# A change to a kernel

A Trainium2 kernel in Tile. Each change is traced through the code before it is run; then its result is given, and at the end why.

## The inputs

From the reference program:

~~~python
D_MODEL = 2048
BATCH = 1
SEQ = 256
DEPTH = 2
CHUNK = 64
Q_BLOCK = 128
N_MIXERS = 2
CONV_WIDTH = 31
N_HEADS = 16
QK_NOPE_DIM = 128
QK_ROPE_DIM = 64
V_HEAD_DIM = 128
Q_LORA_RANK = 512
KV_LORA_RANK = 512
D_FF = 4 * D_MODEL
ROPE_THETA = 10000.0
NORM_EPS = 1e-6
LN_EPS = 1e-5
N_CONV_LAYERS = (DEPTH + 1) // 2
N_MLA_LAYERS = DEPTH // 2
kernel_name = "hybrid_conformer_conv_mla_sqrelu_trunk"
_drawn_inputs = setup_inputs
def setup_inputs(seed: int = 0) -> dict:
    key = jax.random.key(seed)
    ks = iter(jax.random.split(key, 32))
    f32 = jnp.float32
    def dense(shape, fan_in):
        return jax.random.normal(next(ks), shape, f32) * (fan_in ** -0.5)
    def gain(shape):
        return 1.0 + 0.02 * jax.random.normal(next(ks), shape, f32)
    def bias(shape):
        return 0.02 * jax.random.normal(next(ks), shape, f32)
    Nc, Nm, D = N_CONV_LAYERS, N_MLA_LAYERS, D_MODEL
    x = jax.random.normal(next(ks), (BATCH, SEQ, D), f32)
    positions = jnp.broadcast_to(jnp.arange(SEQ, dtype=jnp.int32)[None, :], (BATCH, SEQ))
    return {
        "x": x,
        "positions": positions,
        "norm_mixer_g": gain((DEPTH, D)),
        "norm_mlp_g": gain((DEPTH, D)),
        "conv_w_pw1": dense((Nc, D, 2 * D), D),
        "conv_b_pw1": bias((Nc, 2 * D)),
        "conv_w_dw": dense((Nc, CONV_WIDTH, D), CONV_WIDTH),
        "conv_b_dw": bias((Nc, D)),
        "conv_ln_g": gain((Nc, D)),
        "conv_ln_b": bias((Nc, D)),
        "conv_w_pw2": dense((Nc, D, D), D),
        "conv_b_pw2": bias((Nc, D)),
        "mla_w_in": dense((Nm, D, Q_LORA_RANK + KV_LORA_RANK + QK_ROPE_DIM), D),
        "mla_q_norm_g": gain((Nm, Q_LORA_RANK)),
        "mla_kv_norm_g": gain((Nm, KV_LORA_RANK)),
        "mla_w_q_up": dense((Nm, Q_LORA_RANK, N_HEADS * (QK_NOPE_DIM + QK_ROPE_DIM)), Q_LORA_RANK),
        "mla_w_kv_up": dense((Nm, KV_LORA_RANK, N_HEADS * (QK_NOPE_DIM + V_HEAD_DIM)), KV_LORA_RANK),
        "mla_w_o": dense((Nm, N_HEADS * V_HEAD_DIM, D), N_HEADS * V_HEAD_DIM),
        "mlp_w1": dense((DEPTH, D, D_FF), D),
        "mlp_w2": dense((DEPTH, D_FF, D), D_FF),
        "final_norm_g": gain((D,)),
    }
def setup_inputs(seed=0):
    import zlib
    import numpy as np
    out = dict(_drawn_inputs(seed))
    spreads = {}
    factors = {'norm_mixer_g': 4.019,
     'conv_b_pw1': 4.105,
     'conv_ln_g': 3.94,
     'conv_ln_b': 4.626,
     'conv_b_pw2': 2.671,
     'mla_q_norm_g': 8.0,
     'mla_kv_norm_g': 8.0,
     'final_norm_g': 2.905}
    for name, (base, spread) in spreads.items():
        noise = np.random.default_rng([zlib.crc32(name.encode()), seed]).standard_normal(out[name].shape)
        drawn = base * np.exp(spread * noise) if base else spread * noise
        out[name] = __import__('jax').numpy.asarray(drawn.astype(out[name].dtype))
    for name, factor in factors.items():
        out[name] = (out[name] * factor).astype(out[name].dtype)
    return out
~~~

## The kernel

This version passes the check below. Parts that the changes do not touch are left out, as marked.

~~~python
import math
from contextlib import ExitStack
from fractions import Fraction
import concourse.bass as bass
import concourse.tile as tile
from concourse import mybir
from concourse._compat import with_exitstack
from concourse.masks import make_identity
F32 = mybir.dt.float32
F32R = mybir.dt.float32r
BF16 = mybir.dt.bfloat16
I32 = mybir.dt.int32
AF = mybir.ActivationFunctionType
ALU = mybir.AluOpType
AX = mybir.AxisListType
P = 128
D = 2048
KC = D // P
T = 2
S = T * P
FF = 4 * D
NB = 512
NNB = D // NB
W = 31
PAD = W - 1
H = 16
DN = 128
DR = 64
DV = 128
QR = 512
# ... lines 31 to 39 stand in the diff
WB = 6
LOOK = WB // 2 - 1
LAST_PE = 22
SIDE = 2
LAST_SIDE = (3, 6, 4)
JOIN = 14
LEAD = 7
REST = (16, 18, 22)
LAST_REST = (20, 17, 0)
FILL_AT = (5, 15)
ORDERS = "STSTSTOSTSTSTSTT", "TSTSTSTOSTSTSTST"
N_S, N_G = 9, 2
SEVENS = tuple(((0, 1, 3, 4, 5, 6, 7),) * 3 + (last,) for last in ((0, 2, 4), (0, 2)))
MADE = tuple((range(8),) * 3 + (last,) for last in ((0, 2, 1, 3, 4, 5, 6, 7),) * 2)
LATE_G = ((3, 5, 6, 7), (3, 4, 5, 6, 7))
N_WARM = 14
N_WARM_LN = (8, 26, 14)
EPS = 1e-6
LN_EPS = 1e-5
SCALE = (DN + DR) ** -0.5
NEG = -1.0e30
TWO_PI = 2.0 * math.pi
def two_pi_parts(n, bits=6):
    rest = Fraction("6.283185307179586476925286766559005768394338798750")
    parts, lsb = [], Fraction(1, 8)
# ... lines 65 to 72 left out
def trunk_kernel(
    ctx: ExitStack,
# ... lines 75 to 81 left out
    conv_w_dw: bass.AP,
    conv_b_dw: bass.AP,
    conv_ln_g: bass.AP,
    conv_ln_b: bass.AP,
    conv_w_pw2: bass.AP,
    conv_b_pw2: bass.AP,
    mla_w_in: bass.AP,
    mla_q_norm_g: bass.AP,
    mla_kv_norm_g: bass.AP,
    mla_w_q_up: bass.AP,
    mla_w_kv_up: bass.AP,
    mla_w_o: bass.AP,
    mlp_w1: bass.AP,
    mlp_w2: bass.AP,
    final_norm_g: bass.AP,
    inv_freq: bass.AP,
    out: bass.AP,
):
    nc = tc.nc
    PSUM = bass.MemoryType.PSUM
# ... lines 102 to 108 stand in the diff
        psum_cx[0] = ExitStack()
        psum.clear()
        for kind, n in banks.items():
            psum[kind] = psum_cx[0].enter_context(tc.tile_pool(name=kind + name, bufs=n, space=PSUM, reuse_waits="tile"))
    ctx.callback(lambda: psum_cx[0].close())
    const.tile([P, PAD_CONST], F32, name="pad_const")
    small.tile([P, PAD_SMALL], F32, tag="pad_small", name="pad_small", bufs=1)
    edge = ctx.enter_context(tc.tile_pool(name="edge", bufs=1, side="right"))
    pad_right = edge.tile([P, PAD_RIGHT], F32, name="pad_right")
    nc.gpsimd.memset(pad_right, 0.0)
    uid = [0]
    def nm(s):
        uid[0] += 1
        return f"{s}_{uid[0]}"
    def acc_tile():
        return psum["acc"].tile([P, NB], F32, tag="acc", name=nm("acc"))
    def tr_tile():
        return psum["tr"].tile([P, NB], F32, tag="tr", name=nm("tr")) if "tr" in psum else acc_tile()
    def load(srcs, nj, pool=None):
        shape = [P, nj, sum(src.shape[-1] for src in srcs)]
        if pool is None:
            raw = wpool.tile(shape, F32, tag="raw", name=nm("raw"), bufs=3)
        else:
            raw = pool.tile(shape, F32, tag="more", name=nm("raw"), bufs=1)
        at = 0
        for src in srcs:
            nc.sync.dma_start(raw[:, :, at : at + src.shape[-1]], src)
            at += src.shape[-1]
        return raw
    def split_half(raw, h, eng):
        _, nj, cols = raw.shape
        js = slice(h * nj // 2, (h + 1) * nj // 2)
        hi = wpool.tile([P, nj // 2, cols], F32R, tag="hi", name=nm("hi"), bufs=WB)
        lo = wpool.tile([P, nj // 2, cols], F32R, tag="lo", name=nm("lo"), bufs=WB)
        nc.scalar.activation(hi, raw[:, js, :], AF.Copy)
        eng.tensor_tensor(lo, raw[:, js, :], hi.bitcast(F32), op=ALU.subtract)
        return hi, lo
    def split(raw, eng):
        half = raw.shape[1] // 2
        parts = [split_half(raw, h, eng) for h in range(2)]
        def at_j(j):
            hi, lo = parts[j // half]
            return hi[:, j % half, :], lo[:, j % half, :]
        return at_j
    def load_split(srcs, nj):
        return split(load(srcs, nj), nc.vector)
    def rows(w, k0, nk, c0, n):
        return w[k0 * P : (k0 + nk) * P, c0 : c0 + n].rearrange(
            "(j p) n -> p j n", p=P
        )
    def mm3(ps, sh, sl, mh, ml, start, stop):
        nc.tensor.matmul(ps, sh, mh, start=start, stop=False)
        nc.tensor.matmul(ps, sl, mh, start=False, stop=False)
        nc.tensor.matmul(ps, sh, ml, start=False, stop=stop)
    def hi_part(ps, hi, scale=1.0):
        nc.scalar.activation(hi, ps, AF.Copy, scale=scale)
    def lo_part(ps, hi, lo, scale=None):
        if scale is None:
            nc.vector.tensor_tensor(lo, ps, hi.bitcast(F32), op=ALU.subtract)
        else:
            nc.vector.scalar_tensor_tensor(
                out=lo, in0=ps, scalar=scale, in1=hi.bitcast(F32), op0=ALU.mult, op1=ALU.subtract
# ... lines 171 to 177 stand in the diff
        nc.vector.reciprocal(y, t)
        nc.vector.scalar_tensor_tensor(out=t, in0=y, scalar=-0.5, in1=y, op0=ALU.mult, op1=ALU.mult)
        nc.vector.tensor_tensor(t, t, v, op=ALU.mult)
        nc.vector.scalar_tensor_tensor(out=y, in0=t, scalar=1.5, in1=y, op0=ALU.add, op1=ALU.mult)
        return y
    def warm(fn):
        w = small.tile([P, 1], F32, tag="warm", name=nm("warm"))
        nc.scalar.activation(w, ident[:, 0:1], fn)
    def keep_warm(src, n):
        pt = acc_tile()
        for i in range(n):
            nc.tensor.transpose(pt[:, i % 4 * P : (i % 4 + 1) * P], src, ident)
    def rms_rstd(ssq, n_parts, dim, name):
        ms = small.tile([P, T], F32, tag=f"ms{name}", name=nm("ms"))
        if n_parts > 1:
            nc.vector.tensor_reduce(ms, ssq, axis=AX.X, op=ALU.add)
            nc.vector.tensor_scalar(ms, ms, scalar1=1.0 / dim, scalar2=None, op0=ALU.mult)
        else:
            nc.vector.tensor_scalar(ms, ssq[:, :, 0], scalar1=1.0 / dim, scalar2=None, op0=ALU.mult)
        return rsqrt(ms, T, EPS, name)
    def to_T(src, k0, hi, lo, gain, pt=None):
        pt = pt if pt is not None else tr_tile()
        for j in range(2):
            for t in range(T):
                nc.tensor.transpose(
                    pt[:, j * S + t * P : j * S + (t + 1) * P],
# ... lines 204 to 206 left out
        ps = [pt[:, j * S : (j + 1) * S] for j in range(2)]
        for j in range(2):
            hi_part(ps[j], hi(k0 + j), gain[:, k0 + j : k0 + j + 1])
        for j in range(2):
            lo_part(ps[j], hi(k0 + j), lo(k0 + j), gain[:, k0 + j : k0 + j + 1])
    repool("c", acc=4, tr=1, sum=3)
    xs = main.tile([P, T, D], F32, name="xs")
    for h in range(2):
        for t in range(T):
            (nc.sync, nc.scalar)[t].dma_start(
                xs[:, t, h * (D // 2) : (h + 1) * (D // 2)],
                x[0, t * P : (t + 1) * P, h * (D // 2) : (h + 1) * (D // 2)],
            )
    vec_rows = [(norm_mixer_g, 2 * KC), (norm_mlp_g, 2 * KC), (conv_b_pw1, 2 * KC), (conv_b_dw, KC)]
    vec_rows2 = [(conv_ln_g, KC), (conv_ln_b, KC), (mla_q_norm_g, QR // P), (mla_kv_norm_g, KR // P)]
    ident = const.tile([P, P], F32, name="ident")
    make_identity(nc, ident)
    def stage_rows(pool, srcs, queue):
        stage = pool.tile([P, P], F32, tag="stage", name=nm("stage"), bufs=6)
        at = 0
        for v, r in srcs:
# ... lines 228 to 245 stand in the diff
        xt_cx[0] = ExitStack()
        return xt_cx[0].enter_context(tc.tile_pool(name=name, bufs=bufs, side="right", reuse_waits="tile"))
    ctx.callback(lambda: xt_cx[0].close())
    def open_xt(name):
        pool = right_pool(name, 1)
        xt[:] = [
            pool.tile([P, KC // NNB, 2 * S], F32R, name=nm("xt")) for _ in range(NNB)
        ]
    xhl = lambda k: xt[k // 4][:, k % 4, :]
    xh = lambda k: xhl(k)[:, :S]
    xl = lambda k: xhl(k)[:, S:]
    open_xt("xt0")
    spare = []
    xh_kt = lambda k, t: xh(k)[:, t * P : (t + 1) * P]
    xl_kt = lambda k, t: xl(k)[:, t * P : (t + 1) * P]
    def residual_stage(last, gain, r_scale=None):
        ssq = small.tile([P, T, NNB], F32, tag="ssq", name=nm("ssq")) if last else None
        def add(n, ps, t):
            sl = slice(n * NB, (n + 1) * NB)
            if r_scale is None:
                nc.vector.tensor_tensor(xs[:, t, sl], ps[t], xs[:, t, sl], op=ALU.add)
            else:
                nc.vector.scalar_tensor_tensor(
                    out=xs[:, t, sl], in0=ps[t], scalar=r_scale[:, t : t + 1], in1=xs[:, t, sl],
                    op0=ALU.mult, op1=ALU.add,
                )
        def prepare(n, only=None):
            sl = slice(n * NB, (n + 1) * NB)
            if last:
                if gain is not None:
                    for j in range(2):
                        to_T(xs, 4 * n + 2 * j, xh, xl, gain)
                for t in range(T) if only is None else [only]:
                    nc.scalar.activation(spare[-1](), xs[:, t, sl], AF.Square, accum_out=ssq[:, t, n : n + 1])
        return ssq, add, prepare
    def product_A(w, k_lo, nk, hi, lo, add, prepare, blocks=range(NNB), due=(), finish=None, before=None):
        due = list(due)
        for n in blocks:
            ps = [acc_tile() for _ in range(T)]
            n_end = 3 if finish is not None and n == blocks[-1] else 0
            wjs = []
            def products(u, t):
                for j in range(4):
                    k = 4 * u + j
                    mm3(ps[t], hi(k, t), lo(k, t), *wjs[u](j), k == 0, k == nk - 1)
            for u in range(nk // 4):
                wjs.append(load_split([rows(w, k_lo + 4 * u, 4, n * NB, NB)], 4))
                if u < nk // 4 - n_end:
                    for j in range(4):
                        k = 4 * u + j
                        for t in range(T):
                            mm3(ps[t], hi(k, t), lo(k, t), *wjs[u](j), k == 0, k == nk - 1)
                while due:
                    prepare(due.pop(0))
                if u == 0 and n_end:
                    before()
            if n_end:
                for t in range(T):
                    for u in range(nk // 4 - n_end, nk // 4):
                        products(u, t)
                    add(n, ps, t)
                    prepare(n, t)
                    finish(t)
            else:
                for t in range(T):
                    add(n, ps, t)
                due.append(n)
        while due:
            prepare(due.pop(0))
    NPAIR = FF // P // PARTS // 2
    A11, A22, A12, S3, S1, S2, S4 = range(7)
    class Unit:
        def __init__(self, src, nj, chunks):
            self.src, self.nj, self.chunks = src, nj, chunks
# ... lines 320 to 327 stand in the diff
    def stream(chunks, todo, blocked, pool):
        units = list(dict.fromkeys(unit for unit, _ in chunks))
        raws, parts, homes = {}, {}, {}
        def start(home):
            if len(raws) < len(units):
                unit = units[len(raws)]
                homes[unit] = home
                raws[unit] = load([unit.src], unit.nj, home)
        done = [0]
        def next_step():
            if todo and (todo[0] not in blocked or blocked[todo[0]]()):
                todo.pop(0)()
        def prep():
            n = done[0]
            if n == len(chunks):
                return
            done[0] += 1
            unit, c = chunks[n]
            unit.chunks[c].prep(raws[unit], parts.setdefault(unit, {}))
            if done[0] < len(chunks):
# ... lines 348 to 351 left out
            if c == unit.last_read:
                start(homes[unit])
        for home in (None, None, None, pool):
            start(home)
        for n, (unit, c) in enumerate(chunks):
            chunk = unit.chunks[c]
            while done[0] < min(n + WB, len(chunks)):
                for _ in range(2 if len(todo) > 4 else 1):
                    next_step()
                prep()
            if done[0] == len(chunks):
                for fn in todo[: 2 if n < len(chunks) - 1 else None]:
                    todo.remove(fn)
                    fn()
            chunk.run(parts[unit])
            if chunk.now is not None:
                chunk.now()
            todo += chunk.after
        while todo:
            todo.pop(0)()
    def mlp(layer, ssq, next_gain, finish=None, before=None, last_w1=None):
        w1, w2 = mlp_w1[layer], mlp_w2[layer]
        r2 = small.tile([P, T], F32, tag="r2", name=nm("r2"))
        made_stage, pre, first_tiles, blocked, n_s, sums_left = [], [], {}, {}, [0], []
        def u_tile():
            return first_tiles.pop("u", None) or mp.tile([P, 2, 2 * S], F32, tag="U", name=nm("U"), bufs=2)
        def f_tile():
            return first_tiles.pop("f", None) or mp.tile([P, 8, P], F32, tag="W", name=nm("W"), bufs=1)
        def up_units(hs, q, p, extra):
            sevens = SEVENS[layer][q]
            held = {}
            large = p in sevens or (q == PARTS - 1 and p in LATE_G[layer])
            def up_unit(b):
# ... lines 385 to 391 stand in the diff
                            ps.append(acc_tile())
                        wh, wl = parts.pop(h)
                        for low in (h, 1 - h):
                            for j in range(8):
                                k = 8 * h + j
                                if low:
                                    nc.tensor.matmul(ps[0][:, :S], wl[:, j, :], xh(k), start=False, stop=False)
                                else:
                                    nc.tensor.matmul(ps[0], wh[:, j, :], xhl(k), start=k == 0, stop=k == KC - 1)
                    def out():
                        if b == 0:
                            held["u"] = u_tile()
                        nc.scalar.activation(held["u"][:, b, :], ps[0], AF.Copy)
                    if h == 0:
                        return Chunk(prep, run)
                    return Chunk(prep, run, [add, lambda: None, square, forms, part] + extra if b == 1 else [], now=out)
                unit = Unit(rows(w1, 0, KC, ((q * NPAIR + p) * 2 + b) * P, P), KC, [chunk(h) for h in range(2)])
                unit.last_read = 1
                return unit
# ... lines 411 to 413 left out
            def square():
# ... lines 415 to 417 left out
                if p in sevens:
                    held["f"] = f = f_tile()
                    nc.scalar.activation(f[:, 0:4, :].rearrange("p (b t) n -> p b (t n)", b=2), v, AF.Square)
                    held["src"], shape, tag, n = f[:, 1:8, :], [P, 7, P], "s", N_S
                else:
                    nc.scalar.activation(v, v, AF.Square)
                    held["src"], shape = v, [P, 2, S]
                    tag, n = ("s", N_S) if large else ("g", N_G)
                held["hl"] = [mp.tile(shape, F32R, tag=tag + c, name=nm(tag + c), bufs=n) for c in "hl"]
# ... lines 427 to 440 left out
        def down_units(hs, q, n2, held, final):
# ... lines 442 to 444 left out
            last = q == PARTS - 1
            if last and not made_stage:
                made_stage.append(residual_stage(True, next_gain, r2))
            nssq, _, prepare = made_stage[0] if last else (None, None, None)
# ... lines 449 to 452 left out
            tail = last and n2 == NNB // 2 - 1 and finish is not None
            kept, kept_uv = [], []
            def xs_add(n, src, t):
                sl = slice(n * NB, (n + 1) * NB)
                nc.vector.scalar_tensor_tensor(
                    out=xs[:, t, sl], in0=src, scalar=r2[:, t : t + 1], in1=xs[:, t, sl], op0=ALU.mult, op1=ALU.add
# ... lines 459 to 464 left out
            def plain(p, k, part, n, t):
                gh, gl = (a[:, k, t * P : (t + 1) * P] for a in hs[p])
                bs = n - na
                mm(outs[t, n], gh, gl, part[0][:, bs, :], part[1][:, bs, :], (last or (t, n) == (0, na)) and p == last_plain and k == 1)
# ... lines 469 to 484 left out
            def end():
                if not last:
# ... lines 487 to 506 left out
            def plain_unit(p):
                def chunk(k):
                    def prep(raw, parts):
                        parts[k] = hi_lo(2)
# ... lines 511 to 521 left out
                    if p == NPAIR - 2 and last and n2 == NNB // 2 - 1:
# ... lines 523 to 527 left out
            def seven_unit(p):
# ... lines 529 to 531 left out
                def run(names):
                    def fn(parts):
                        for name, f, key, i in names:
                            part = parts[key]
                            mm(name, *gh_gl(f), part[0][:, i, :], part[1][:, i, :],
                               closing and (not last or name in ("P1", "Q5", "Q6", "Q7")))
                    return fn
                def close_one():
                    sums_left.append(n2)
                    kept_uv.append(mp.tile([P, 2, NB], F32, tag="W", name=nm("W"), bufs=1))
# ... lines 542 to 545 left out
                def close_four():
                    while todo and last:
                        todo.pop(0)()
                    first, *others = early()
                    if not last:
# ... lines 551 to 554 left out
                def sums(raw):
                    x.append(raw.rearrange("p j (b n) -> p (j b) n", b=2))
                    tt.extend(mp.tile([P, 2, NB], F32, tag=c, name=nm(c), bufs=1) for c in ("T", "V"))
                    nc.vector.tensor_tensor(
                        tt[0], x[0][:, 0:1, :].broadcast_to([P, 2, NB]), x[0][:, 1:3, :], op=ALU.add
                    )
                def one(raw, parts):
                    parts["one"] = hi_lo(1)
                    split_into(parts["one"], x[0][:, 1:2, :])
                    nc.vector.tensor_tensor(tt[1][:, 0, :], tt[0][:, 0, :], x[0][:, 2, :], op=ALU.add)
                def two(raw, parts):
                    parts["two"] = hi_lo(2)
                    split_into(parts["two"], x[0][:, 2:4, :])
                    nc.vector.tensor_tensor(tt[1][:, 1, :], tt[1][:, 0, :], x[0][:, 3, :], op=ALU.add)
                def t13(raw, parts):
                    parts["t13"] = hi_lo(2)
                    split_into(parts["t13"], tt[0])
                def t24(raw, parts):
                    parts["t24"] = hi_lo(2)
                    split_into(parts["t24"], tt[1])
                return [
                    Chunk(one, run([("P1", A11, "one", 0)]), now=close_one if closing else None, ahead=sums),
                    Chunk(
                        two, run([("Q3", S4, "two", 0), ("P2", A12, "two", 1)]),
                        now=close_two if closing and not last else None,
                    ),
                    Chunk(t13, run([("Q5", S1, "t13", 0), ("Q7", S3, "t13", 1)])),
                    Chunk(
                        t24, run([("Q6", S2, "t24", 0), ("P4", A22, "t24", 1)]),
                        now=(close_four if closing else leave if not last and n2 == q % 2 else None),
# ... lines 585 to 587 left out
            for p in range(NPAIR):
                chunks, last_read = seven_unit(p) if p in sevens else plain_unit(p)
                unit = Unit(rows(w2, 2 * (q * NPAIR + p), 2, na * NB, 2 * NB), 2, chunks)
# ... lines 591 to 593 left out
        with ExitStack() as cx:
            mp = cx.enter_context(tc.tile_pool(name=f"mp{layer}", bufs=1, reuse_waits="tile"))
            todo, chunks = [], []
            spare.append(lambda: mp.tile([P, 2, NB], F32, tag="W", name=nm("W"), bufs=1)[:, 0, :])
            def norm():
                r = rms_rstd(ssq, NNB, D, "n")
                nc.vector.tensor_tensor(r2, r, r, op=ALU.mult)
# ... lines 601 to 616 left out
                    units = down_units(now, q, n2, run, final)
                    sevens = [p for p in SEVENS[layer][q]]
                    plain = [p for p in range(NPAIR) if p not in sevens]
                    if more:
                        for c in ORDERS[not final]:
                            put(more.pop(0) if c == "T" else units[(sevens if c == "S" else plain).pop(0)])
                        if not final:
                            assert not more and not sevens and not plain
                    else:
                        for unit in units:
                            put(unit)
                    if final:
                        run = ({}, set())
            with tc.manual_schedule():
                first_tiles.update(u=u_tile(), f=f_tile())
                stream(chunks, todo, blocked, mp)
            return made_stage[0][0], [lambda fn=fn, n=n: fn(n) for fn, n in pre]
    with ExitStack() as cx:
        cv = cx.enter_context(tc.tile_pool(name="cv", bufs=1, reuse_waits="tile"))
# ... lines 636 to 645 stand in the diff
        xn = cv.tile([P, T, D], F32, tag="tok", name="xn")
        b2 = cv.tile([P, D], F32, name="b2")
        cn = cv.tile([P, T, D], F32, tag="tok", name="cn")
        cv.tile([P, PAD_SH], F32, name="pad_sh")
        sh = cv.tile([P, KC, S], F32R, name="sh")
        sl_ = cv.tile([P, KC, S], F32R, name="sl_")
        cv.tile([P, PAD_STATS], F32, name="pad_stats")
        stats = cv.tile([P, T, KC // 2, 6], F32, name="stats")
        UC = 2
        NU = UC * KC
        raws, wjs = {}, {}
        def conv_load(n):
            if n < NU:
                c, k = n // UC, n % UC * 8
                raws[n] = load(
                    [rows(conv_w_pw1[0], k, 8, c * P, P), rows(conv_w_pw1[0], k, 8, D + c * P, P)], 8
                )
            elif n < NU + KC // 2:
                raws[n] = load([rows(conv_w_pw2[0], 2 * (n - NU), 2, 0, 2 * NB)], 2)
# ... lines 665 to 670 left out
        def conv_w(n, j):
            half = raws[n].shape[1] // 2
            hi, lo = wjs[n, j // half]
            return hi[:, j % half, :], lo[:, j % half, :]
# ... lines 675 to 687 left out
        def sum_tile():
            return psum["sum"].tile([P, NB], F32, tag="sum", name=nm("sum"))
# ... lines 690 to 693 left out
        def glu(c):
            ub = ubs[c] = cv2.tile([P, PAD + S], F32, tag="ub", name=nm("ub"), bufs=3)
            (nc.vector if c == KC - 1 else nc.gpsimd).memset(ub[:, 0:PAD], 0.0)
            sg = cv2.tile([P, S], F32, tag="sg", name=nm("sg"), bufs=1)
            va, ga = pss.pop(c)
            nc.scalar.activation(sg, ga[:, :S], AF.Sigmoid, bias=b_pw1[:, KC + c : KC + c + 1])
            if c == KC - 1:
                nc.vector.scalar_tensor_tensor(
                    out=ub[:, PAD:], in0=va[:, :S], scalar=b_pw1[:, c : c + 1], in1=sg, op0=ALU.add, op1=ALU.mult
                )
            else:
                vb = cv2.tile([P, S], F32, tag="vb", name=nm("vb"), bufs=1)
                nc.scalar.activation(vb, va[:, :S], AF.Identity, bias=b_pw1[:, c : c + 1])
                nc.gpsimd.tensor_tensor(ub[:, PAD:], vb, sg, op=ALU.mult)
        def product(c, w):
            pr = cv2.tile([P, S], F32, tag="tp", name=nm("tp"), bufs=sum(LAST_SIDE))
            nc.scalar.activation(pr, ubs[c][:, w : w + S], AF.Copy, scale=tap(c, w))
            return pr
        def diag(c, w):
            dg = cv2.tile([P, P], F32, tag="dg", name=nm("dg"), bufs=LAST_PE)
# ... lines 714 to 721 left out
        def start_sum(c):
            w = 0
            if c < KC - 1:
                pcs[c] = sum_tile()[:, :S]
                nc.scalar.activation(
                    pcs[c], ubs[c][:, 0:S], AF.Identity, bias=b_dw[:, c : c + 1], scale=tap(c, 0)
# ... lines 728 to 746 left out
        def dve_tap(c):
# ... lines 748 to 752 left out
            if c == KC - 1 and w == LAST_PE + n_side(c):
                nc.vector.tensor_scalar(
                    out, ubs[c][:, w : w + S], scalar1=tap(c, w), scalar2=b_dw[:, c : c + 1],
# ... lines 756 to 758 left out
            if not left[c]:
                if c == KC - 1:
                    half = cv2.tile([P, S], F32, tag="half", name=nm("half"), bufs=1)
# ... lines 762 to 770 left out
        def dve_taps(c, fill):
            n, last = 0, turns.get("last")
            lead = 0 if c in (0, KC - 1) else LEAD
            while sum(len(v) for v in left.values()) > rest(c):
# ... lines 775 to 779 left out
                k = next((k for k in ready[:2] if k != last), None)
# ... lines 781 to 788 left out
                last = turns["last"] = k
# ... lines 790 to 811 left out
                ))
            return fill
        conv_load(0)
        conv_load(1)
        w_rows = []
        for i in range(4):
            w_rows.append(cv.tile([P, P], F32, tag="stage", name=nm("stage"), bufs=6))
            taps = conv_w_dw[0].rearrange("w (c p) -> (w c) p", p=P)[i * NW : (i + 1) * NW, :]
            nc.sync.dma_start(w_rows[i][:NW, :], taps)
        conv_load(2)
        vecs2_rows = stage_rows(cv, vec_rows2, nc.sync)
        nc.sync.dma_start(b2, conv_b_pw2[0:1, :].partition_broadcast(P))
        with tc.manual_schedule():
            warm(AF.Sqrt)
            xst = cv.tile([P, NNB, 6], F32, name="xst")
            xsq = cv.tile([P, 2], F32, name="xsq")
            xmv = cv.tile([P, 2], F32, name="xmv")
            ms0 = cv.tile([P, T], F32, name="ms0")
            for h in range(2):
                hs = slice(h * D // 2, (h + 1) * D // 2)
# ... lines 832 to 838 stand in the diff
            nc.vector.tensor_tensor(ms0[:, 0:1], ms0[:, 0:1], xmv[:, 1:2], op=ALU.add)
            nc.vector.tensor_scalar(
                ms0[:, 1:2], xsq[:, 0:1], scalar1=xsq[:, 1:2], scalar2=1.0 / D, op0=ALU.add, op1=ALU.mult
            )
            r0 = rsqrt(ms0, T, EPS, "n")
            def norm0(n):
                for t in range(T):
                    nc.vector.tensor_scalar(
                        xn[:, t, n * NB : (n + 1) * NB], xs[:, t, n * NB : (n + 1) * NB],
                        scalar1=r0[:, t : t + 1], scalar2=None, op0=ALU.mult,
                    )
            def turn0(n):
                for j in range(2):
                    pt = acc_tile() if n == 2 else sum_tile() if n == 1 or j == 1 else None
                    to_T(xn, 4 * n + 2 * j, xh, xl, g_mix[0], pt)
            for n in range(NNB):
                norm0(n)
            conv_half(0, 0)
            turn0(0)
            conv_half(0, 1)
            conv_load(3)
            turn0(1)
            pss[0] = [acc_tile() for _ in range(2)]
            conv_half(1, 0)
            turn0(2)
            conv_half(1, 1)
            conv_mm(0, 0)
# ... lines 866 to 872 stand in the diff
                nc.tensor.transpose(pt[:, i * NW : (i + 1) * NW], w_rows[i][:NW, :], ident[:NW, :NW])
            nc.vector.tensor_copy(w_dw, pt[:, : 4 * NW])
            conv_split(2)
            conv_mm(0, 12)
            for c in range(1, KC + 1):
                n = UC * c
                conv_load(n + 3)
                glu(c - 1)
                fill = ln_stats(c - 4 if c < KC else KC - 3) if c > 3 else []
                fill, copies = fill[:T], fill[T:]
                if c < KC:
                    pss[c] = [acc_tile() for _ in range(2)]
                conv_half(n + (c < KC), 0)
                start_sum(c - 1)
                if c < KC:
                    conv_half(n + 1, 1)
                    dve_taps(c - 1, fill)
                    conv_load(n + 4)
                    side_sum(c - 1)
                    conv_mm(c, 0, 8)
# ... lines 893 to 917 left out
            mv = small.tile([P, T, 2], F32, tag="mv", name=nm("mv"))
# ... lines 919 to 931 left out
            def ln_swish(jj):
                pt = tr_tile()
                for j in range(2):
                    k = 2 * jj + j
                    for t in range(T):
                        nc.tensor.transpose(
                            pt[:, j * S + t * P : j * S + (t + 1) * P], cn[:, t, k * P : (k + 1) * P], ident
                        )
                for j in range(2):
                    k = 2 * jj + j
                    nc.scalar.activation(
                        pt[:, j * S : (j + 1) * S], pt[:, j * S : (j + 1) * S], AF.Silu,
                        bias=ln_b[:, k : k + 1], scale=ln_g[:, k : k + 1],
                    )
                sp = pt.rearrange("p (j n) -> p j n", j=2)
# ... lines 947 to 957 left out
            for m in range(NP):
# ... lines 959 to 962 left out
                for j in range(2):
                    k = 2 * m + j
                    wh, wl = conv_w(NU + m, j)
                    for b in range(2):
                        bs = slice(b * NB, (b + 1) * NB)
# ... lines 968 to 973 left out
                t, i = divmod(m, NNB)
                sl = slice(i * NB, (i + 1) * NB)
                nc.vector.tensor_tensor(xs[:, t, sl], xs[:, t, sl], b2[:, sl], op=ALU.add)
        ssq, add, prepare = residual_stage(True, g_mlp[0])
# ... lines 978 to 980 left out
        product_A(conv_w_pw2[0], 0, KC, sh_kt, sl_kt, add, prepare, range(2, NNB), range(2))
    HR = DR // 2
    with tc.tile_pool(name="rt", bufs=1, reuse_waits="tile") as rt:
# ... lines 984 to 992 left out
        MAGIC = 1.5 * 2.0**23
# ... lines 994 to 997 left out
        def turns(dst, src, unit):
            nc.vector.tensor_scalar(
                dst, src, scalar1=1.0 / (TWO_PI * unit), scalar2=MAGIC, op0=ALU.mult, op1=ALU.add
            )
            nc.vector.tensor_scalar(dst, dst, scalar1=MAGIC, scalar2=unit, op0=ALU.subtract, op1=ALU.mult)
        def off(dst, src, k, i):
            nc.vector.scalar_tensor_tensor(
                out=dst, in0=k, scalar=-PI_PARTS[i], in1=src, op0=ALU.mult, op1=ALU.add
# ... lines 1006 to 1026 left out
        sin = const.tile([P, T, HR], F32, name="sin")
        cos = const.tile([P, T, HR], F32, name="cos")
# ... lines 1029 to 1032 left out
    ssq, due = mlp(0, ssq, g_mix[1])
    with ExitStack() as cx:
        at = cx.enter_context(tc.tile_pool(name="at", bufs=1, reuse_waits="tile"))
        at2 = cx.enter_context(tc.tile_pool(name="at2", bufs=2, reuse_waits="tile"))
        scratch = at.tile([P, NB], F32, name="scratch")
        spare.append(lambda: scratch)
        def rope(dst, src, t, nh, eng):
# ... lines 1040 to 1042 left out
            m = [at2.tile([P, 4, HR], F32, tag=f"m{i}", name=nm("m"), bufs=1)[:, :nh, :] for i in range(4)]
# ... lines 1044 to 1047 left out
            eng.tensor_tensor(dst[:, :, 0:HR], m[0], m[1], op=ALU.subtract)
            eng.tensor_tensor(dst[:, :, HR:DR], m[2], m[3], op=ALU.add)
# ... lines 1050 to 1056 left out
        def unit(key, srcs, shape):
            pieces[key] = len(units)
            units.append((srcs, shape))
        for u in range(KC // 2):
            unit(("kv", u), [rows(mla_w_in[0], 2 * u, 2, QR, 2 * NKV)], [P, 2, 2 * NKV])
        for u in range(KC // 4):
            unit(("q", u), [rows(mla_w_in[0], 4 * u, 4, 0, QR)], [P, 4, QR])
# ... lines 1064 to 1081 left out
        for m in range(H // 2):
            unit(("o", m), [rows(mla_w_o[0], 2 * m, 2, 0, 2 * NB)], [P, 2, 2 * NB])
        raws, parts = {}, {}
        def u_load(n):
            if n < len(units):
                srcs, shape = units[n]
                raw = raws[n] = wpool.tile(shape, F32, tag="raw", name=nm("raw"), bufs=3)
                for i, src in enumerate(srcs):
                    dst = raw if len(srcs) == 1 else raw[:, i : i + 1, :]
                    if len(src.shape) == 4:
                        dst = dst.rearrange("p j (h n) -> p j h n", h=src.shape[2])
                    nc.sync.dma_start(dst, src)
# ... lines 1094 to 1096 left out
        def w_at(key, j):
            n = pieces[key]
            half = units[n][1][1] // 2
            hi, lo = parts[n, j // half]
            return hi[:, j % half, :], lo[:, j % half, :]
# ... lines 1102 to 1112 left out
        kvh = at.tile([P, KR // P, S], F32R, name="kvh")
        kvl = at.tile([P, KR // P, S], F32R, name="kvl")
        qh = at.tile([P, QR // P, S], F32R, name="qh")
        ql = at.tile([P, QR // P, S], F32R, name="ql")
        kpA = at.tile([P, S], F32R, name="kpA")
        kpB = at.tile([P, S], F32R, name="kpB")
        qpB = [at.tile([P, HG, S], F32R, name=f"qpB{i}") for i in range(2)]
# ... lines 1120 to 1130 left out
        pad_o = at.tile([P, PAD_O], F32, name="pad_o")
        nc.gpsimd.memset(pad_o, 0.0)
        oh = at.tile([P, H, S], F32R, name="oh")
        ol = at.tile([P, H, S], F32R, name="ol")
        kvh_k, kvl_k, qh_k, ql_k = (lambda k, a=a: a[:, k, :] for a in (kvh, kvl, qh, ql))
        def squares(src, dim):
            sq = small.tile([P, T, 1], F32, tag="sq", name=nm("sq"))
# ... lines 1138 to 1218 left out
        def qp_turn(g, m):
            pt = tr_tile()
            for i in range(2):
                for t in range(T):
                    nc.tensor.transpose(
                        pt[:, i * S + t * P : i * S + (t + 1) * P],
# ... lines 1225 to 1230 left out
            o = pt.rearrange("p (i n) -> p i n", i=2)
# ... lines 1232 to 1271 left out
        def weights_turn(h):
            pr = prs.pop(h)
            pt = tr_tile()
            for b in range(3):
                nc.tensor.transpose(pt[:, b * P : (b + 1) * P], pr[:, b * P : (b + 1) * P], ident)
            pT = pTs[h] = gp[0].tile([P, 3 * P], F32, tag="pT", name=nm("pT"))
            nc.scalar.activation(pT, pt[:, : 3 * P], AF.Copy)
# ... lines 1279 to 1290 left out
        def o_piece(k):
# ... lines 1292 to 1296 left out
            for b in range(2):
                bs = slice(b * NB, (b + 1) * NB)
                for t in range(T):
                    mm3(ps_o[b][t], oh_kt(k, t), ol_kt(k, t), wh[:, bs], wl[:, bs], k == 0, k == H - 1)
        with tc.manual_schedule():
# ... lines 1302 to 1307 left out
            ckv = at.tile([P, T, KR + DR], F32, tag="cx", name="ckv")
            ps = [[acc_tile() for _ in range(2)] for _ in range(T)]
            for k in range(KC):
# ... lines 1311 to 1315 left out
                if k == KC - 4:
                    r = rms_rstd(ssq, NNB, D, "n")
# ... lines 1318 to 1328 left out
            for k in range(KC):
# ... lines 1330 to 1338 left out
                if k == 3:
                    normed(ckv, KR, sq)
                    kps = []
                    for t in range(T):
                        kp = at2.tile([P, 1, DR], F32, tag="kp", name=nm("kp"), bufs=1)
# ... lines 1344 to 1349 left out
                if k == 9:
                    to_T(ckv, 0, kvh_k, kvl_k, g_kv)
                if k == 11:
                    to_T(ckv, 2, kvh_k, kvl_k, g_kv)
                if k == 13:
                    pt = tr_tile()
                    for t in range(T):
                        nc.tensor.transpose(pt[:, t * P : (t + 1) * P], kps[t][:, : 2 * DR], ident)
                        nc.tensor.transpose(pt[:DR, S + t * P : S + (t + 1) * P], kps[t][:, 2 * DR :], ident)
                    nc.scalar.activation(kpA, pt[:, :S], AF.Copy)
                    nc.scalar.activation(kpB[:DR, :], pt[:DR, S:], AF.Copy)
            cq = at.tile([P, T, QR], F32, tag="cx", name="cq")
            for t in range(T):
                nc.scalar.activation(cq[:, t, :], ps[t], AF.Copy, scale=r[:, t : t + 1])
            sq = squares(cq, QR)
# ... lines 1365 to 1369 left out
            normed(cq, QR, sq)
# ... lines 1371 to 1373 left out
            to_T(cq, 0, qh_k, ql_k, g_q)
            to_T(cq, 2, qh_k, ql_k, g_q)
# ... lines 1376 to 1422 left out
        ssq, add, prepare = residual_stage(True, g_mlp[1])
# ... lines 1424 to 1426 left out
        product_A(mla_w_o[0], 0, H, oh_kt, ol_kt, add, prepare, range(2, NNB), range(2))
# ... lines 1428 to 1432 left out
    def gained(t, n):
        sl = slice(n * NB, (n + 1) * NB)
        nc.vector.tensor_tensor(xs[:, t, sl], xs[:, t, sl], fin["g"][:, sl], op=ALU.mult)
    def finish(ssq, t):
        v = small.tile([P, 1], F32, tag="msf", name=nm("ms"))
        w = small.tile([P, 1], F32, tag="wsf", name=nm("ws"))
        y = small.tile([P, 1], F32, tag="ysf", name=nm("ys"))
        q = small.tile([P, 1], F32, tag="qsf", name=nm("qs"))
        n = NNB - 1
        nc.vector.scalar_tensor_tensor(
            out=part[t], in0=ssq[:, t, n : n + 1], scalar=1.0 / D, in1=part[t], op0=ALU.mult, op1=ALU.add
        )
        n = NNB - 2
        nc.vector.tensor_scalar(v, ssq[:, t, n : n + 1], scalar1=1.0 / D, scalar2=part[t], op0=ALU.mult, op1=ALU.add)
        nc.scalar.activation(w, v, AF.Sqrt)
        nc.vector.reciprocal(y, w)
        nc.vector.scalar_tensor_tensor(out=q, in0=y, scalar=v, in1=y, op0=ALU.mult, op1=ALU.mult)
        nc.vector.tensor_scalar(q, q, scalar1=-0.5, scalar2=1.5, op0=ALU.mult, op1=ALU.add)
        nc.vector.tensor_tensor(y, y, q, op=ALU.mult)
        for n in range(NNB):
            ob = xs[:, t, n * NB : (n + 1) * NB]
            if n >= NNB // 2:
                nc.vector.scalar_tensor_tensor(
                    out=ob, in0=ob, scalar=y, in1=fin["g"][:, n * NB : (n + 1) * NB], op0=ALU.mult, op1=ALU.mult
                )
            else:
                nc.scalar.activation(ob, ob, AF.Copy, scale=y)
            nc.sync.dma_start(out[0, t * P : (t + 1) * P, n * NB : (n + 1) * NB], ob)
    part = []
    def before(ssq):
        for t in range(T):
            m = small.tile([P, 1], F32, tag="msp", name=nm("msp"))
            nc.vector.tensor_reduce(m, ssq[:, t, : NNB // 2], axis=AX.X, op=ALU.add)
            nc.vector.tensor_scalar(m, m, scalar1=1.0 / D, scalar2=EPS, op0=ALU.mult, op1=ALU.add)
            part.append(m)
            for n in range(NNB // 2):
                gained(t, n)
    mlp(1, ssq, None, finish, before, load_gain)
_INS = [
    "x", "positions", "norm_mixer_g", "norm_mlp_g", "conv_w_pw1", "conv_b_pw1", "conv_w_dw", "conv_b_dw",
    "conv_ln_g", "conv_ln_b", "conv_w_pw2", "conv_b_pw2", "mla_w_in", "mla_q_norm_g", "mla_kv_norm_g",
    "mla_w_q_up", "mla_w_kv_up", "mla_w_o", "mlp_w1", "mlp_w2", "final_norm_g",
]
def kernel(**inputs):
    import numpy as np
    import concourse.bacc as bacc
    from concourse.bass_utils import run_bass_kernel_spmd
    nc = bacc.Bacc("TRN2", target_bir_lowering=False, num_devices=1, dynamic_dma_scratch_size=1024)
    arrays, args = {}, []
    given = {name: np.ascontiguousarray(inputs[name]) for name in _INS}
    given["inv_freq"] = (10000.0 ** (-np.arange(0, DR, 2, dtype=np.float64) / DR)).astype(np.float32)[None, :]
    for name, a in given.items():
        arrays[f"in_{name}"] = a
        args.append(nc.dram_tensor(f"in_{name}", a.shape, mybir.dt.from_np(a.dtype), kind="ExternalInput").ap())
# ... lines 1487 to 1491 left out
~~~

## The check

Each version is built for the chip and then run in the instruction-level simulator with its race detector on. The run must end, and the outputs must be finite and agree with the reference within bounds. A version can fail by a data race, a semaphore race, a deadlock, NaN or inf, wrong values, a read of memory that it has not written, or a refusal by the build. The simulator fills memory that was never written with NaN and refuses most reads of bytes that still belong to an earlier tile. Tile gives a tile its slot at its first write; tiles of one tag take their slots in the order in which the code first writes them, while other ready work may be reordered; a deadlock over slots is found when the kernel is built.

## Change 1, to the kernel above

~~~diff
--- before.py
+++ after.py
@@ -31,9 +31,10 @@
 KR = 512
 CHUNK = 64
 PARTS = 4
-PAD_CONST = 24
-PAD_SMALL = 32
+PAD_CONST = 40
+PAD_SMALL = 16
 PAD_RIGHT = 40
+LO_GAP = 64
 PAD_SH = 16
 PAD_STATS = 48
 PAD_O = 64
@@ -102,7 +103,7 @@
     const = ctx.enter_context(tc.tile_pool(name="const", bufs=1))
     main = ctx.enter_context(tc.tile_pool(name="main", bufs=1))
     wpool = ctx.enter_context(tc.tile_pool(name="wpool", bufs=2))
-    small = ctx.enter_context(tc.tile_pool(name="small", bufs=2))
+    small = ctx.enter_context(tc.tile_pool(name="small", bufs=1))
     psum, psum_cx = {}, [ExitStack()]
     def repool(name, **banks):
         psum_cx[0].close()
@@ -171,7 +172,7 @@
             )
     def rsqrt(ms, n, eps, name):
         v = small.tile([P, n], F32, tag=f"v{name}", name=nm("v"))
-        y = small.tile([P, n], F32, tag=f"y{name}", name=nm("y"))
+        y = small.tile([P, n], F32, tag=f"y{name}", name=nm("y"), bufs=2)
         t = small.tile([P, n], F32, tag=f"t{name}", name=nm("t"))
         nc.vector.tensor_scalar(v, ms, scalar1=eps, scalar2=None, op0=ALU.add)
         nc.scalar.activation(t, v, AF.Sqrt)
@@ -228,18 +229,19 @@
             queue.dma_start(stage[at : at + r, :], v.rearrange("a (c p) -> (a c) p", p=P))
             at += r
         return stage
-    def turn(dst, stage):
-        n = dst.shape[-1]
+    def turn(dsts, stage):
+        n = sum(dst.shape[-1] for dst in dsts)
         pt = tr_tile()
         nc.tensor.transpose(pt[:, :n], stage[:n, :], ident[:n, :n])
-        nc.vector.tensor_copy(dst, pt[:, :n])
+        at = 0
+        for dst in dsts:
+            nc.vector.tensor_copy(dst, pt[:, at : at + dst.shape[-1]])
+            at += dst.shape[-1]
     n_vecs, n_vecs2 = (sum(r for _, r in v) for v in (vec_rows, vec_rows2))
-    vecs = const.tile([P, n_vecs], F32, name="vecs")
-    vecs2 = const.tile([P, n_vecs2], F32, name="vecs2")
+    vecs = const.tile([P, 4 * KC], F32, name="vecs")
+    vecs2 = const.tile([P, n_vecs2 - 2 * KC], F32, name="vecs2")
     g_mix = [vecs[:, 0:KC], vecs[:, KC : 2 * KC]]
     g_mlp = [vecs[:, 2 * KC : 3 * KC], vecs[:, 3 * KC : 4 * KC]]
-    b_pw1 = vecs[:, 4 * KC : 6 * KC]
-    b_dw = vecs[:, 6 * KC : 7 * KC]
     xt_cx, xt = [ExitStack()], []
     def right_pool(name, bufs):
         xt_cx[0].close()
@@ -320,8 +322,10 @@
     class Chunk:
         def __init__(self, prep, run, after=(), now=None, ahead=None):
             self.prep, self.run, self.after, self.now, self.ahead = prep, run, after, now, ahead
-    def hi_lo(n):
-        return [wpool.tile([P, n, NB], F32R, tag=c, name=nm(c), bufs=WB) for c in ("hi", "lo")]
+    def hi_lo(n, at=0):
+        hi = wpool.tile([P, n, NB], F32R, tag="hi", name=nm("hi"), bufs=WB)
+        lo = wpool.tile([P, n * NB + LO_GAP], F32R, tag="lo", name=nm("lo"), bufs=WB)
+        return [hi, lo[:, at : at + n * NB].rearrange("p (a b) -> p a b", b=NB)]
     def split_into(parts, src):
         nc.scalar.activation(parts[0], src, AF.Copy)
         nc.vector.tensor_tensor(parts[1], src, parts[0].bitcast(F32), op=ALU.subtract)
@@ -385,7 +389,7 @@
                 ps = []
                 def chunk(h):
                     def prep(raw, parts):
-                        parts[h] = [a.rearrange("p a (j n) -> p (a j) n", n=P) for a in hi_lo(2)]
+                        parts[h] = [a.rearrange("p a (j n) -> p (a j) n", n=P) for a in hi_lo(2, LO_GAP - 8)]
                         split_into(parts[h], raw[:, 8 * h : 8 * h + 8, :])
                     def run(parts):
                         if not ps:
@@ -636,10 +640,14 @@
         cv2 = cx.enter_context(tc.tile_pool(name="cv2", bufs=2, reuse_waits="tile"))
         squares_to = cv.tile([P, NB], F32, name="squares_to")
         spare.append(lambda: squares_to)
-        ln_g = vecs2[:, 0:KC]
-        ln_b = vecs2[:, KC : 2 * KC]
-        g_q = vecs2[:, 2 * KC : 2 * KC + QR // P]
-        g_kv = vecs2[:, 2 * KC + QR // P :]
+        vecs_cv = cv.tile([P, n_vecs - 4 * KC], F32, name="vecs_cv")
+        vecs2_cv = cv.tile([P, 2 * KC], F32, name="vecs2_cv")
+        b_pw1 = vecs_cv[:, 0 : 2 * KC]
+        b_dw = vecs_cv[:, 2 * KC : 3 * KC]
+        ln_g = vecs2_cv[:, 0:KC]
+        ln_b = vecs2_cv[:, KC : 2 * KC]
+        g_q = vecs2[:, 0 : QR // P]
+        g_kv = vecs2[:, QR // P :]
         NW = W * KC // 4
         w_dw = cv.tile([P, W * KC], F32, name="w_dw")
         vecs_rows = stage_rows(cv, vec_rows, nc.scalar)
@@ -832,7 +840,7 @@
                 nc.scalar.activation(xn[:, 1, hs], xs[:, 1, hs], AF.Square, accum_out=xsq[:, h : h + 1])
             for n in range(NNB):
                 nc.vector.bn_stats(xst[:, n, :], xs[:, 0, n * NB : (n + 1) * NB])
-            turn(vecs, vecs_rows)
+            turn((vecs, vecs_cv), vecs_rows)
             keep_warm(xs[:, 1, D - P :], N_WARM)
             nc.vector.bn_aggr(xmv, xst.rearrange("p a b -> p (a b)"))
             nc.vector.tensor_tensor(ms0[:, 0:1], xmv[:, 0:1], xmv[:, 0:1], op=ALU.mult)
@@ -866,7 +874,7 @@
             turn0(3)
             conv_mm(0, 4)
             conv_load(4)
-            turn(vecs2, vecs2_rows)
+            turn((vecs2_cv, vecs2), vecs2_rows)
             conv_mm(0, 8)
             pt = tr_tile()
             for i in range(4):
~~~

### Trace

1. The hunks in order.
- Constants: `PAD_CONST` 24→40, `PAD_SMALL` 32→16, new `LO_GAP = 64`.
- Pool `small`: default `bufs` 2→1. Every `small` tag without its own `bufs` drops to one slot: `ms*`, `v*`, `t*`, `ssq`, `r2`, `sq`, `mv`, `warm`, `msf`, `wsf`, `ysf`, `qsf`, `msp`.
- `rsqrt`: tag `y*` gets `bufs=2`.
- `turn`: takes a list of destinations and copies consecutive columns of one PSUM tile.
- `vecs` shrinks to 4·KC columns and `vecs2` to `n_vecs2 - 2 * KC`; `b_pw1` and `b_dw` leave this place.
- `hi_lo(n, at)`: the `lo` tile becomes `[P, n*NB + 64]` and is viewed from column `at`.
- The up-projection calls `hi_lo(2, LO_GAP - 8)`.
- In `cv`: new `vecs_cv` and `vecs2_cv`; `b_pw1`, `b_dw`, `ln_g`, `ln_b`, `g_q` and `g_kv` are re-sliced.
- Two `turn` calls pass the pairs.

2. Does the split of the vectors keep its columns? The rows of `vec_rows` are 32, 32, 32, 16, so `n_vecs` = 112. `vecs` has 64 columns and `vecs_cv` 48. `turn((vecs, vecs_cv), vecs_rows)` gives n = 112, with copies from pt[:, 0:64] and pt[:, 64:112]. Staged rows 64 to 95 are `conv_b_pw1` and 96 to 111 are `conv_b_dw`; `b_pw1 = vecs_cv[:, 0 : 2 * KC]` and `b_dw = vecs_cv[:, 2 * KC : 3 * KC]` match them.

3. The second set has rows 16, 16, 4, 4, so `n_vecs2` = 40. `vecs2_cv` has 32 columns and `vecs2` 8. The call is `turn((vecs2_cv, vecs2), vecs2_rows)`, so LN gain and bias fill columns 0:32 of the new tile, and q and kv gains fill 0:4 and 4:8 of `vecs2`. The slices `vecs2[:, 0 : QR // P]` and `vecs2[:, QR // P :]` agree. The order of the pair differs from the first call, and correctly so.

4. Are the moved vectors written before use and alive at use? `turn0(0)`, which reads `g_mix`, and `glu(0)`, which reads `b_pw1`, both follow the first `turn`. `ln_swish` reads `ln_g` after the second. The printed uses of `b_pw1`, `b_dw`, `ln_g` and `ln_b` lie inside the `cv` block, while the attention gains stay in `const`. The added operation is a VectorE fp32 copy from PSUM to SBUF, which is legal; both copies are on VectorE and read the one finished transpose. Closed.

5. Does the shifted `lo` view stay in its tile? For n = 2 the tile has 1024 + 64 = 1088 elements, and `at` = 56 gives 56:1080. For n = 1 it is 0:512 of 576. The start of 56·4 = 224 bytes is a multiple of 4, as the Trainium skill's page "SBUF — State Buffer" requires of a 4-byte operand. The up view is `[P, 2, 512]` rearranged by "p a (j n) -> p (a j) n" with n = 128, giving `[P, 8, 128]`, contiguous, the same shape as `raw[:, 8h:8h+8, :]`. `split_into` writes all 1024 elements that the matmuls read; the gap is never read. The tag order hi, lo is unchanged, with six slots each.

6. Space: `lo` slots grow by 256 bytes each, six of them, or 1536 bytes per partition; `const` loses vector columns, `small` loses second slots, `cv` gains 80 columns. The total cannot be formed from the printed lines.

7. Next, the single-slot pool. The question for each tag is whether two tiles are needed at once.
- `warm`: written, never read. Harmless.
- `v`, `t`, `ms` in `rsqrt` and `rms_rstd`: read only inside the call, so the next call comes after the last reader. `y` escapes as `r`, and has two slots.
- `sq`: `normed(ckv, KR, sq)` at k == 3 precedes `squares(cq, QR)`. `normed` is left out, but its argument is consumed there.
- `ssq`: the stage before `mlp` fills it and `norm()` reads it through `rms_rstd`; the new stage's first write is in a later `prepare`. In attention the read at `k == KC - 4` precedes `residual_stage(True, g_mlp[1])`.
- `r2`: layer 1's tile is first written in its `norm()`, after layer 0's last `xs_add` in program order.
- `msf`, `wsf`, `ysf`, `qsf`: `finish(ssq, 0)` ends its uses before `finish(ssq, 1)` writes them, if the calls come one t after the other; this only serialises.

8. One tag remains, `msp`. In `before(ssq)`:
`for t in range(T):` / `m = small.tile([P, 1], F32, tag="msp", name=nm("msp"))` / `nc.vector.tensor_reduce(m, ...)` / `nc.vector.tensor_scalar(m, m, ...)` / `part.append(m)`.
The tile is kept in a list, so it outlives its trip. Trip t = 0: m0 gets the only `msp` slot at its `tensor_reduce` and becomes `part[0]`. Then `gained(0, 0)` and `gained(0, 1)` run on `xs`. Trip t = 1: m1 is first written by `tensor_reduce`, and needs the slot held by m0.

9. When is m0 released? Its later accessors are in `finish(ssq, 0)`: `out=part[t], in0=ssq[:, t, n : n + 1], ... in1=part[t]`, and then `scalar2=part[t]`. So m0's release follows `finish(ssq, 0)`, which is later in program order than m1's write. Formerly two slots held both; the name given by `nm("msp")` does not separate slots, as the tag decides.

10. Could reordering rescue it by moving `finish(ssq, 0)` ahead of m1's write? The data would permit it: `finish(ssq, 0)` does not read m1. But `before` is handed to `mlp(1, ssq, None, finish, before, load_gain)`, and the work of `mlp` is issued by `stream(chunks, todo, blocked, mp)` under `with tc.manual_schedule():`, which keeps the written order. The exact call lines in `down_units` are left out; `before` cannot be called after `finish(ssq, 0)`, however, since that reads `part[0]`. Both the blocked `tensor_reduce` and the releasing `tensor_scalar` are on VectorE, whose queue the Trainium skill calls strict FIFO. The reduce waits for a release that stands behind it in the same queue.

11. Could the outcome be overwritten data instead? A slot is given only after release, so m1 does not take m0's bytes early; the cycle over the slot is what shows, while building.

12. Weighing: the vector split, the shifted view and the other single-slot tags trace clean on the printed lines. The space total stays open with small net growth. The `msp` pair is two live tiles on one slot with the release after the second write, independent of data. The forecast is a deadlock over the `msp` slot, found when the kernel is built.

Verdict before the run: it deadlocks (chance of passing: 4 in 100).

### Result

The version deadlocked.

~~~text
DeadlockException: Deadlock detected!
Tile msp_3338_18751 (needed by I-18752, InstTensorReduce from kernel.py::1473) is waiting for a slot of tag 'msp' of pool 'small' (bufs=1); all of that tag's slots are held by msp_3337_18746.
If the tiles on a line above must be live at the same time, raise bufs= for their tag or give some of them another tag.
  line 1496, in kernel: with tile.TileContext(nc) as tc:
~~~

## Trying a fix

Steps 8 to 10 found this fault. The message's waiting tile msp_3338_18751 is m of trip t = 1 in `before`, its InstTensorReduce the trip's first write; the holder msp_3337_18746 is m of trip t = 0, kept as `part[0]`, in pool small with bufs=1. Two slots for `msp` suffice.

~~~diff
--- before.py
+++ after.py
@@ -1470,5 +1470,5 @@
     def before(ssq):
         for t in range(T):
-            m = small.tile([P, 1], F32, tag="msp", name=nm("msp"))
+            m = small.tile([P, 1], F32, tag="msp", name=nm("msp"), bufs=T)
             nc.vector.tensor_reduce(m, ssq[:, t, : NNB // 2], axis=AX.X, op=ALU.add)
             nc.vector.tensor_scalar(m, m, scalar1=1.0 / D, scalar2=EPS, op0=ALU.mult, op1=ALU.add)
~~~

With `bufs=T` both entries of `part` own a slot, as before the change, and `before` runs once, so no third tile asks for one. The new slot costs at most 32 bytes per partition in `small`. The build placed everything up to this late point, so the other single-slot tags mostly got through; what remains is a space limit, the moved offsets, or a fault in `finish` that the deadlock hid. Chance of passing: 85 in 100.

The patched version passed the check.

The run confirms that two `msp` slots cure the fault: both entries of `part` now fit, with no order added. `ssq` and `r2` pass with one slot each, in this layout. The patch gives up only the one-slot default for `msp`. The forecast's "`before` runs once" rested on left-out call lines. The patched version was not run on a chip, and the single-slot tags were not tested one by one.

## Why change 1 failed

The deciding rule is in the kernel's loop and the slot allocation: tiles of one tag that live together need as many slots, and a slot is freed only after the last use of its tile. Before the change the pool's default `bufs=2` covered the two trips of `T = 2`, so `part` could keep both tiles until `finish` had read them.

On a chip. The build stops while the instructions are being ordered, so no program exists and nothing reaches a chip.

The trace in hindsight. The verdict before the run was right, and steps 8 to 10 decided it. Step 8's "One tag remains" passes over `mv`, which step 1 lists and step 7 does not treat; the printed lines make one `mv` tile, and the patched version keeps its one slot. Step 7 closed `ssq` and `r2` on program order, with `prepare` and `norm()` partly on left-out lines; the patched version leaves both at one slot and passes, so for slots that closing held. Step 10 rested on the left-out call lines of `down_units`, but argued from `part` that `before` must precede `finish`. The patched version keeps the vector split, the `LO_GAP` view and one slot for every tag but `msp` that change 1 left with one, so the check bears those out. The space total that step 6 left open fits in this layout.

To carry over. When a pool's default `bufs` is lowered, look at each tag without its own `bufs` for tiles that are still used after the next tile of the tag is first written, such as tiles kept in a list or closure across loop trips. Compare the number alive at each first write, the new tile included, with the slots left.
